# Reordering the first expert pair: routing ranks, the destination table and early gate/up work around PSUM bank 7

A Trainium2 kernel in raw Bass, reviewed for correctness before it was run.

## The reference

~~~python
import jax, jax.numpy as jnp
from jax import lax
import numpy as np
D_MODEL = 2048
BATCH = 1
SEQ = 256
DEPTH = 1
DEC_BATCH = 8
DEC_SEQ = 4
PAST_LEN = 2048
PAGE_SIZE = 128
D_MIX = D_MODEL
D_CONV = D_MIX // 2
D_POOL = D_MIX - D_CONV
CONV_HEADS = 8
CONV_WIDTH = 31
POOL_WINDOWS = (2, 4, 8, 16)
N_POOL_GROUPS = len(POOL_WINDOWS)
POOL_GROUP_DIM = D_POOL // N_POOL_GROUPS
POOL_MAX_W = max(POOL_WINDOWS)
N_EXPERT_GROUPS = 4
EXPERTS_PER_GROUP = 8
N_EXPERTS = N_EXPERT_GROUPS * EXPERTS_PER_GROUP
TOP_K_IN_GROUP = 2
D_EXPERT = 512
PROJ_COLS = 2 * D_CONV + D_POOL
EPS = 1e-6
kernel_name = "hymba_conv_pool_hiermoe_step"
def rmsnorm(x, g):
    xf = x.astype(jnp.float32)
    y = xf * lax.rsqrt(jnp.mean(xf * xf, axis=-1, keepdims=True) + EPS)
    return (y * g.astype(jnp.float32)).astype(x.dtype)
def layernorm(x, g, b):
    xf = x.astype(jnp.float32)
    mu = jnp.mean(xf, axis=-1, keepdims=True)
    var = jnp.mean(jnp.square(xf - mu), axis=-1, keepdims=True)
    y = (xf - mu) * lax.rsqrt(var + EPS)
    return (y * g.astype(jnp.float32) + b.astype(jnp.float32)).astype(x.dtype)
def conv_mixer(v, gate, buf, w_dw, b_dw, ln_g, ln_b):
    a = v * jax.nn.sigmoid(gate)
    ext = jnp.concatenate([buf.astype(a.dtype), a], axis=1)
    y = lax.conv_general_dilated(
        ext, w_dw[:, None, :], window_strides=(1,), padding='VALID',
        dimension_numbers=('NWC', 'WIO', 'NWC'), feature_group_count=D_CONV)
    y = layernorm(y + b_dw, ln_g, ln_b)
    return jax.nn.silu(y), ext[:, -(CONV_WIDTH - 1):]
def pool_mixer(u, buf, pos0, w_pool, pool_scale):
    B, T, _ = u.shape
    P = POOL_MAX_W - 1
    ext = jnp.concatenate([buf.astype(u.dtype), u], axis=1)
    c = jnp.cumsum(ext.astype(jnp.float32), axis=1)
    c = jnp.pad(c, ((0, 0), (1, 0), (0, 0)))
    pos = pos0 + jnp.arange(T, dtype=jnp.float32)
    means = []
    for g, w in enumerate(POOL_WINDOWS):
        sl = slice(g * POOL_GROUP_DIM, (g + 1) * POOL_GROUP_DIM)
        s = c[:, P + 1:P + 1 + T, sl] - c[:, P + 1 - w:P + 1 - w + T, sl]
        cnt = jnp.minimum(pos + 1.0, float(w))
        means.append(s / cnt[None, :, None])
    mean = jnp.concatenate(means, axis=-1)
    s = (mean - u.astype(jnp.float32)).astype(u.dtype)
    s = s.reshape(B, T, N_POOL_GROUPS, POOL_GROUP_DIM)
    out = jnp.einsum('btgc,gcd->btgd', s, w_pool).reshape(B, T, D_POOL) * pool_scale
    return out, ext[:, -P:]
def hier_moe(h, w_rg, b_rg, w_re, b_re, w_gate, w_up, w_down):
    B, T, D = h.shape
    hf = h.reshape(-1, D)
    N = hf.shape[0]
    glog = (hf @ w_rg).astype(jnp.float32) + b_rg.astype(jnp.float32)
    gprob = jax.nn.softmax(glog, axis=-1)
    g_sel = jnp.argmax(glog, axis=-1)
    p_g = jnp.take_along_axis(gprob, g_sel[:, None], axis=-1)
    elog = ((hf @ w_re).astype(jnp.float32) + b_re.astype(jnp.float32)).reshape(N, N_EXPERT_GROUPS, EXPERTS_PER_GROUP)
    elog_sel = jnp.take_along_axis(elog, g_sel[:, None, None], axis=1)[:, 0]
    top_v, top_i = lax.top_k(elog_sel, TOP_K_IN_GROUP)
    w_top = jax.nn.softmax(top_v, axis=-1) * p_g
    expert_id = g_sel[:, None] * EXPERTS_PER_GROUP + top_i
    gates = jnp.sum(jax.nn.one_hot(expert_id, N_EXPERTS, dtype=jnp.float32) * w_top[..., None], axis=1)
    y = jnp.zeros((N, D), jnp.float32)
    for e in range(N_EXPERTS):
        a = jax.nn.silu(hf @ w_gate[e]) * (hf @ w_up[e])
        y = y + gates[:, e:e + 1] * (a @ w_down[e]).astype(jnp.float32)
    return y.astype(h.dtype).reshape(B, T, D)
def layer(x, pos0, conv_buf, pool_buf, g_mix, w_in, w_dw, b_dw, ln_g, ln_b, w_pool, pool_scale, w_out,
          g_ffn, w_rg, b_rg, w_re, b_re, w_gate, w_up, w_down):
    h = rmsnorm(x, g_mix)
    p = h @ w_in
    v, gate, u = p[..., :D_CONV], p[..., D_CONV:2 * D_CONV], p[..., 2 * D_CONV:]
    yc, new_conv = conv_mixer(v, gate, conv_buf, w_dw, b_dw, ln_g, ln_b)
    yp, new_pool = pool_mixer(u, pool_buf, pos0, w_pool, pool_scale)
    x = x + jnp.concatenate([yc, yp], axis=-1) @ w_out
    x = x + hier_moe(rmsnorm(x, g_ffn), w_rg, b_rg, w_re, b_re, w_gate, w_up, w_down)
    return x, new_conv, new_pool
def setup_inputs(seed: int = 0) -> dict:
    key = jax.random.key(seed)
    ks = jax.random.split(key, 24)
    f = jnp.float32
    nrm = lambda k, shape, s: jax.random.normal(k, shape, f) * s
    return {
        "x_prompt": nrm(ks[0], (BATCH, SEQ, D_MODEL), 1.0),
        "x_sample": nrm(ks[1], (DEC_BATCH, DEC_SEQ, D_MODEL), 1.0),
        "state_conv": nrm(ks[2], (DEPTH, DEC_BATCH, CONV_WIDTH - 1, D_CONV), 0.5),
        "state_pool": nrm(ks[3], (DEPTH, DEC_BATCH, POOL_MAX_W - 1, D_POOL), 1.0),
        "g_mix": 1.0 + nrm(ks[4], (DEPTH, D_MODEL), 0.02),
        "w_in": nrm(ks[5], (DEPTH, D_MODEL, PROJ_COLS), D_MODEL ** -0.5),
        "w_dw": nrm(ks[6], (DEPTH, CONV_WIDTH, D_CONV), CONV_WIDTH ** -0.5),
        "b_dw": nrm(ks[7], (DEPTH, D_CONV), 0.02),
        "ln_g": 1.0 + nrm(ks[8], (DEPTH, D_CONV), 0.02),
        "ln_b": nrm(ks[9], (DEPTH, D_CONV), 0.02),
        "w_pool": nrm(ks[10], (DEPTH, N_POOL_GROUPS, POOL_GROUP_DIM, POOL_GROUP_DIM), POOL_GROUP_DIM ** -0.5),
        "pool_scale": 1.0 + nrm(ks[11], (DEPTH, D_POOL), 0.1),
        "w_out": nrm(ks[12], (DEPTH, D_MIX, D_MODEL), 0.5 * D_MIX ** -0.5),
        "g_ffn": 1.0 + nrm(ks[13], (DEPTH, D_MODEL), 0.02),
        "w_rg": nrm(ks[14], (DEPTH, D_MODEL, N_EXPERT_GROUPS), D_MODEL ** -0.5),
        "b_rg": nrm(ks[15], (DEPTH, N_EXPERT_GROUPS), 0.01),
        "w_re": nrm(ks[16], (DEPTH, D_MODEL, N_EXPERTS), D_MODEL ** -0.5),
        "b_re": nrm(ks[17], (DEPTH, N_EXPERTS), 0.01),
        "w_gate": nrm(ks[18], (DEPTH, N_EXPERTS, D_MODEL, D_EXPERT), D_MODEL ** -0.5),
        "w_up": nrm(ks[19], (DEPTH, N_EXPERTS, D_MODEL, D_EXPERT), D_MODEL ** -0.5),
        "w_down": nrm(ks[20], (DEPTH, N_EXPERTS, D_EXPERT, D_MODEL), D_EXPERT ** -0.5),
        "g_final": 1.0 + nrm(ks[21], (D_MODEL,), 0.02),
    }
def reference(x_prompt, x_sample, state_conv, state_pool, g_mix, w_in, w_dw, b_dw, ln_g, ln_b, w_pool,
              pool_scale, w_out, g_ffn, w_rg, b_rg, w_re, b_re, w_gate, w_up, w_down, g_final):
    xp, xs = x_prompt, x_sample
    conv_p, conv_s, pool_p, pool_s = [], [], [], []
    for l in range(DEPTH):
        wl = (g_mix[l], w_in[l], w_dw[l], b_dw[l], ln_g[l], ln_b[l], w_pool[l], pool_scale[l], w_out[l],
              g_ffn[l], w_rg[l], b_rg[l], w_re[l], b_re[l], w_gate[l], w_up[l], w_down[l])
        zc = jnp.zeros((xp.shape[0], CONV_WIDTH - 1, D_CONV), xp.dtype)
        zp = jnp.zeros((xp.shape[0], POOL_MAX_W - 1, D_POOL), xp.dtype)
        xp, ncp, npp = layer(xp, 0, zc, zp, *wl)
        xs, ncs, nps = layer(xs, PAST_LEN, state_conv[l], state_pool[l], *wl)
        conv_p.append(ncp); conv_s.append(ncs); pool_p.append(npp); pool_s.append(nps)
    y_prompt = rmsnorm(xp, g_final)
    y_sample = rmsnorm(xs, g_final)
    return (y_prompt, y_sample, jnp.stack(conv_p), jnp.stack(conv_s), jnp.stack(pool_p), jnp.stack(pool_s))
_drawn_inputs = setup_inputs
def setup_inputs(seed=0):
    import zlib
    import numpy as np
    out = dict(_drawn_inputs(seed))
    spreads = {}
    factors = {'ln_g': 3.552, 'b_rg': 68.228, 'g_final': 21.127, 'ln_b': 10.268, 'b_re': 6.452}
    for name, (base, spread) in spreads.items():
        noise = np.random.default_rng([zlib.crc32(name.encode()), seed]).standard_normal(out[name].shape)
        drawn = base * np.exp(spread * noise) if base else spread * noise
        out[name] = __import__('jax').numpy.asarray(drawn.astype(out[name].dtype))
    for name, factor in factors.items():
        out[name] = (out[name] * factor).astype(out[name].dtype)
    return out
~~~

## The kernel before

This version passed the check below.

Parts that the change does not touch are left out, as marked.

~~~python
import concourse.bass as bass
from concourse import mybir
from contextlib import ExitStack
F32 = mybir.dt.float32
I32 = mybir.dt.int32
ALU = mybir.AluOpType
ACT = mybir.ActivationFunctionType
AXX = mybir.AxisListType.X
P = 128
D = 2048
KT = D // P
SEQ, NSEQ, SLEN = 256, 8, 4
NS = NSEQ * SLEN
NTOK = SEQ + NS
TS = (128, 128, 32)
T0 = (0, 128, 256)
TT = len(TS)
LANDING = (2, 0, 1)
assert sum(TS) == NTOK and T0[2] == SEQ and TS[2] == NS
QC = D // 4
CT = 8
DC = CT * P
W, HC = 31, 30
PERC = 2 * W + 4
HP = 15
AEXT = HC + NTOK
ULINE = HP + SEQ + NSEQ * (HP + SLEN)
SM0 = HP + SEQ
NE, NG, EG = 32, 4, 8
FE = 512
NR = NG + NE
EPS = 1e-6
BIG = 1e30
BLK = 64
EARLY = 3
CAP = 64
OVP = (2 * NTOK // CAP + 1) // 2
PAIRS = NE // 2
NBLK = 2 * (PAIRS + OVP)
PAD = 4096
AWAKE_START = (7, 0, 0)
HISTB = (4, 6, 7, 5, 4, 6)
ROWB = (2, 3, 4, 0, 1)
SELB = (0, 1, 7, 0)
PARTB = ((0, 1, 6, 7), (4, 5, 2, 3))
GU_WORDS = KT * 2 * FE
WD_WORDS = (FE // P) * D
O_HT = 0
O_UL = O_HT + KT * NTOK
O_HIST = O_UL + CT * ULINE
O_ST = O_HIST + CT * NSEQ * HC
O_PROW = O_ST + CT * NTOK
O_AW = O_PROW + DC
O_HW = O_AW + 2 * AEXT
O_ACC = O_HW + 2 * NSEQ * (HC + SLEN)
O_VW = O_ACC + 2 * NTOK
O_SG = O_VW + 2 * NTOK
assert O_SG + 2 * NTOK <= GU_WORDS and CT * NTOK <= GU_WORDS - O_AW
O_MIX = GU_WORDS
O_WDR = O_MIX + CT * NTOK
O_WS = O_HIST
assert 4 * ULINE <= CT * NSEQ * HC
O_YC = O_MIX + KT * NTOK
O_AK = O_YC + CT * NTOK
AK = HC + NS
UK = HP + NS
O_UK = O_AK + CT * AK
# ... lines 68 to 70 left out
WSLOT = KT * 2 * P
class Chain:
    def __init__(self, engine, sem):
        self.engine, self.sem, self.base, self.n = engine, sem, 0, 0
    def step(self, ins):
        ins.then_inc(self.sem, 1)
        self.n += 1
# ... lines 78 to 86 left out
def hybrid_decoder_step(nc, x_prompt, x_sample, state_conv, state_pool, g_mix, w_in, w_dw, b_dw, ln_g, ln_b,
# ... lines 88 to 90 left out
    with ctx:
        def sb(name, shape, dt=F32):
            return ctx.enter_context(nc.sbuf_tensor(name, shape, dt))
        def sem(name):
            return ctx.enter_context(nc.semaphore(name))
        yexp_dram = nc.dram_tensor("expert_rows", [NTOK * 4, D // 2], F32).ap()
# ... lines 97 to 175 left out
        ps = [ctx.enter_context(nc.psum_tensor(f"bank{b}", [P, 512], F32)) for b in range(8)]
# ... lines 177 to 365 left out
        COL = 2 * P
        @block.sync
        def _(sp):
# ... lines 369 to 378 left out
            for c in range(4):
                sp.wait_ge(vg_mm if c < 2 else u_mm, 14 + 2 * c if c < 2 else 2 * c - 2)
                sp.dma_start(wsl[c % 2], win[:, :, 2 * DC + (3 - c) * COL:2 * DC + (4 - c) * COL]).then_inc(slot_in[c % 2], 16)
            sp.wait_ge(u_mm, 6)
# ... lines 383 to 387 left out
            def load_first(e):
                for g, src in ((0, wgate), (1, wup)):
                    w = src[:, bass.DynSlice(e, 1), 0:2, :].rearrange("p o k f -> p (o k f)")
                    sp.dma_start(wgu_first[:, g, :, :].rearrange("p k f -> p (k f)"), w).then_inc(first_in, 16)
            def load_wd_part(e, s, h, j):
                w = wdown[:, bass.DynSlice(e, 1), h, j, :].rearrange("p o d -> p (o d)")
# ... lines 394 to 423 left out
            def gate_up(e, n, s):
                for c in range(2):
                    sp.wait_ge(gu_used, 4 * n + 2 * c - 2)
                    for g in range(2):
                        load_gu(e, c, g, s)
            def gate_up_quarters(e, n, s):
                for c, k0, k1 in ((0, 2 * s, 4), (0, 4, 8), (1, 8, 12), (1, 12, 16)):
                    sp.wait_ge(gu_used, 4 * n - 4 + k1 // 4)
                    for g in range(2):
                        w = (wgate, wup)[g][:, e:e + 1, k0:k1, :].rearrange("p o k f -> p (o k f)")
                        sp.dma_start(wgu[:, c, g, k0 - 8 * c:k1 - 8 * c, :].rearrange("p k f -> p (k f)"), w).then_inc(quarter_in[k1 // 4 - 1], 16)
            def first_gate_up(e, n):
                sp.wait_ge(gu_used, 4 * n - 7)
                load_first(e)
            def down(e, n, s):
# ... lines 439 to 475 left out
            for s in range(2):
                sp.wait_ge(y_out[s], 16 * (PAIRS - s))
            sp.wait_ge(gu_used, 4 * (NE - 1) + 2)
            for t in range(2):
                for c in range(2):
                    sp.dma_start(yg[:, t, c, :], by_token[T0[t]:T0[t] + P, c * D:(c + 1) * D]).then_inc(yg_in[t][c], 16)
            sp.wait_ge(gu_used, 4 * NE)
            for c in range(2):
                for q in range(4):
# ... lines 485 to 497 left out
        def _(pe):
# ... lines 499 to 564 left out
            for cc in range(2):
                values_unscaled(cc, scale_rows if cc else None).then_inc(vg_mm, 1)
            taps_and_states()
            pe.wait_ge(slot_in[1], 16)
            for cc in range(2):
                dense(2 + cc, 1, cc, hT, each=hT_ready if cc == 0 else None).then_inc(vg_mm, 1)
            pe.wait_ge(v_evac, 2)
            with pe.Fori(1, 4) as g:
# ... lines 573 to 583 left out
            def pool_inputs(m):
                c, r = m % 2, m // 2
                pe.wait_ge(slot_in[c], 16 * (5 + r))
                if r == 0:
                    pe.wait_ge(v_evac if c == 0 else g_evac, CT)
                else:
                    pe.wait_ge(u_evac[c], 2)
                for cc in range(2):
                    if m == 3 and cc == 1:
                        pe.wait_ge(sq_ready, 1)
                        channel_sum(5, sqw[:, 0:2, :]).then_inc(sumsq_mm, 1)
                    dense(2 * c + cc, c, cc, hT, between=sum_of_channels if m == 2 and cc == 1 else None).then_inc(u_mm, 1)
            def sum_of_channels():
                pe.wait_ge(sum_ready, 1)
# ... lines 598 to 647 left out
            def square_sums(parts):
                for part in parts:
                    for t in range(TT):
                        pe.matmul(ps[7][0:TS[t], t:t + 1], part[:, T0[t]:T0[t] + TS[t]], ones[:, 0:1], start=False, stop=False)
            def first_squares():
                pe.matmul(ps[7][:, 0:TT], zero[:, :], ones[:, 0:TT], start=True, stop=False)
                pe.wait_ge(sq_added, KT // 2 - 1)
                pe.wait_ge(x1_squared, KT // 2)
                square_sums((sq_sum[:, 0, :], sq_sum[:, 1, :], sq_pair[1][:, 0, :]))
            def token_rows(i):
# ... lines 658 to 660 left out
                for q in range(4):
                    last = pe.transpose(ps[ROWB[i % len(ROWB)]][0:TS[t], q * P:(q + 1) * P],
                                        xTk[:, 4 * o + q, T0[t]:T0[t] + TS[t]], ident[:, :])
                last.then_inc(row_mm, 1)
            for n in range(KT):
                a = 1 - n % 4 // 2
                if n % 2 == 0:
                    pe.wait_ge(slot_in[a], 16 * (n // 4) + (16 * 7 if a else 16 * 8))
                if n >= 2:
                    pe.wait_ge(x1_ready[n % 2], n // 2)
# ... lines 671 to 674 left out
                elif n > 1:
                    dense(n % 2, a, n % 2, mixT, between=first_squares if n == KT - 1 else None).then_inc(o_mm, 1)
                if n >= 2 and n % 2 == 0:
                    router(n // 2 - 1)
# ... lines 679 to 681 left out
            square_sums((sq_pair[1][:, 1, :],))
            pe.matmul(ps[7][:, 0:TT], zero[:, :], ones[:, 0:TT], start=False, stop=True).then_inc(norm_mm, 1)
            token_rows(1)
            pe.wait_ge(both_ready, 1)
            pe.wait_ge(logT_ready, 1)
            for t in range(TT):
                last = pe.matmul(ps[6][0:TS[t], t * NR:(t + 1) * NR], logT[:, T0[t]:T0[t] + TS[t]], both[0:BLK + NR, :], start=True, stop=True)
            last.then_inc(logit_mm, 1)
            for i in range(2, 6):
                token_rows(i)
            def ranks(bank, at, n, picks):
                pe.matmul(ps[bank][:, at:at + TT * n], earlier[:, :], picks, start=True, stop=False)
                for b in range(TT - 1):
                    last = pe.matmul(ps[bank][:, at + (b + 1) * n:at + TT * n].rearrange("p (t e) -> p t e", e=n), ones[:, :],
                                     picks[:, b:b + 1, :].to_broadcast([P, TT - 1 - b, n]), start=False, stop=(b == TT - 2))
                return last
            pe.wait_ge(first_pick, 1)
            ranks(7, 0, 2, picked[:, :, :]).then_inc(first_rank_mm, 1)
            for i in range(6, 4 * TT):
                token_rows(i)
            def all_ranks():
                pe.wait_ge(pick_ready, 1)
                ranks(6, 0, NE, rc[:, :, :]).then_inc(rank_mm, 1)
                for b in range(TT):
                    last = pe.matmul(ps[5][:, 0:NE], ones[0:TS[b], :], rc[0:TS[b], b, :], start=(b == 0), stop=(b == TT - 1))
                last.then_inc(rank_mm, 1)
            pe.wait_ge(row_evac, 4 * TT)
            pe.wait_ge(rest_zero, 2)
            def select(m, b):
                if b == 0:
                    if isinstance(m, int) and m == 0:
                        pe.wait_ge(first_hot, 1)
                    else:
                        pe.wait_ge(hot_ready, m)
                if b == 3:
                    pe.wait_ge(xgT_ready, 4 * m + 1)
                for k in range(4 * b, 4 * b + 4):
                    for t in range(TT):
                        last = pe.matmul(ps[SELB[b]][:, (k % 4) * P:(k % 4 + 1) * P], x1r[:, t, k * P:(k + 1) * P], hot[:, t, :],
                                         start=(t == 0), stop=(t == TT - 1))
                last.then_inc(xgT_mm, 1)
            def rows_by_gate_up(s, k0, k1):
                for k in range(k0, k1):
                    w = wgu_first[:, :, k, :] if s == 1 and k < 2 else wgu[:, k // 8, :, k % 8, :]
                    for h in range(2):
                        mm = pe.matmul(ps[4 + s][BLK * h:BLK * (h + 1), :], xgT[:, k, BLK * s:BLK * (s + 1)],
                                       w[:, :, 256 * h:256 * (h + 1)], start=(k == 0), stop=(k == KT - 1))
                return mm
            def pair(i, first=False, ahead=True, last=False, over=False):
                for s in range(2):
                    n = 2 * i + s
                    for c in range(4):
                        if first and s == 0:
                            for b in ((0, 1), (), (2, 3), ())[c]:
                                select(0, b)
                            if c == 0:
                                all_ranks()
                        if s == 0:
                            pe.wait_ge(xgT_ready, 4 * i + c + 1)
                        if last:
                            pe.wait_ge(quarter_in[c], 32 * s + 32 * EARLY + 32)
                        elif isinstance(n, int) and 0 < n <= EARLY:
                            pe.wait_ge(quarter_in[c], 32 * n)
                        elif c % 2 == 0:
                            if isinstance(n, int) and n == 0:
                                pe.wait_ge(gu_in[c // 2], 32)
                            else:
                                pe.wait_ge(gu_in[c // 2], 32 * n - 32 * EARLY + (-32 if over else 32))
                        if s == 1 and c == 0 and not last:
                            pe.wait_ge(first_in, 32 * i + 32)
                        rows_by_gate_up(s, 2 if last and s == 1 and c == 0 else 4 * c, 4 * c + 4).then_inc(gu_used, 1)
                    if first and s == 1:
                        pe.wait_ge(dst_ready, 2)
                    if ahead:
                        for b in ((0,), (1, 2, 3))[s] if first else (2 * s, 2 * s + 1):
                            select(i + 1, b)
                    if last and s == 0:
                        pe.wait_ge(last_ready, 1)
                        for t in range(TT):
                            ins = pe.transpose(ps[7][:, T0[t]:T0[t] + TS[t]], last_hot[0][0:TS[t], t, :], ident[0:TS[t], 0:TS[t]])
                        ins.then_inc(last_mm, 1)
                        pe.wait_ge(first_in, 32 * i + 32)
                        rows_by_gate_up(1, 0, 2)
                    pe.wait_ge(a_ready, n + 1)
                    for j in range(2):
                        mm = pe.transpose(ps[6][:, j * P:(j + 1) * P], a_sb[:, j * P:(j + 1) * P], ident[:, :])
                    mm.then_inc(at_mm, 1)
                    pe.wait_ge(aT_ready, n + 1)
                    def down(q, m):
                        half, j = q // 2, q % 2
                        for h in range(2):
                            mm = pe.matmul(ps[2 + m][BLK * h:BLK * (h + 1), :],
                                           aT[:, j * P + BLK * half:j * P + BLK * (half + 1)],
                                           wdn[s][half][:, j * D + 1024 * h + 512 * m:j * D + 1024 * h + 512 * (m + 1)],
                                           start=(q == 0), stop=(q == 3))
                        return mm
                    if last and s == 1:
                        for m in range(2):
                            for q in range(4):
                                if m == 0 and q % 2 == 0:
                                    pe.wait_ge(wd_in[s][q // 2], 16 * i + 32)
                                mm = down(q, m)
                                if m == 1:
                                    mm.then_inc(wd_used, 1)
                                elif q == 3:
                                    mm.then_inc(last_down, 1)
                    else:
                        for q in range(4):
                            if q % 2 == 0:
                                pe.wait_ge(wd_in[s][q // 2], 16 * i + 32)
                            down(q, 0)
                            down(q, 1).then_inc(wd_used, 1)
                    if first and s == 0:
                        pe.wait_ge(oh_ready, 1)
                        for c in range(2 * TT):
                            mm = pe.matmul(ps[7][:, 0:2 * NBLK].rearrange("p (v s) -> p v s", v=2), ohw[0:TS[c % TT], c, :],
                                           tables[0:TS[c % TT], :, c, :], start=(c == 0), stop=(c == 2 * TT - 1))
                        mm.then_inc(tab_mm, 1)
            pair(0, first=True)
            pair(1)
            with pe.Fori(2, PAIRS - 1) as i:
                pair(i)
            pe.wait_ge(over_ready, 1)
            n_over = pe.value_load(eid_i[0:1, 2 * OVP:2 * OVP + 1], min_val=0, max_val=2 * OVP)
            pair(PAIRS - 1, ahead=False, last=True)
            with pe.If(n_over > 0):
                with pe.Fori(0, OVP) as j:
                    for b in range(4):
                        select(PAIRS + j, b)
                    pair(PAIRS + j, ahead=False, over=True)
                pe.wait_ge(y1_ready, NE + 2 * OVP)
            pe.wait_ge(lastT_ready, 1)
            for t in range(2):
                if t == 1:
                    pe.wait_ge(act_over, 1)
                for m in range(2):
# ... lines 818 to 835 left out
        def _(act):
# ... lines 837 to 839 left out
            act.wait_ge(const_ready, 2)
            act.activation(ssp[:, 0:1], ones[:, 0:1], ACT.Sqrt)
            for i, t in enumerate(LANDING):
                if i == TT - 1:
                    act.wait_ge(pvT_mm, 1)
                    act.copy(pvT[:, :], ps[7][:, 0:64]).then_inc(pvT_ready, 1)
                for b in range(4):
                    act.wait_ge(xT_mm, 4 * i + b + 1)
                    act.copy(xTk[:, 4 * b:4 * b + 4, T0[t]:T0[t] + TS[t]],
                             ps[b][:, 0:4 * TS[t]].rearrange("p (k t) -> p k t", k=4)).then_inc(xT_ready, 1)
            act.wait_ge(act_in, 1)
            act.activation(sq[:, :], va[:, :], ACT.Sqrt).then_inc(sqrt_done, 1)
# ... lines 852 to 927 left out
            def token_rows(i):
                o, t = i // TT, i % TT
                act.wait_ge(row_mm, i + 1)
                act.copy(x1r[0:TS[t], t, :].rearrange("r (k p) -> r k p", k=KT)[:, :, 32 * o:32 * o + 32],
                         ps[ROWB[i % len(ROWB)]][0:TS[t], :].rearrange("r (p k) -> r k p", k=KT)).then_inc(row_evac, 1)
            for n in range(KT // 2 - 1):
                token_square(n, 0, 2)
# ... lines 935 to 948 left out
            def residual_in_order():
                for t in range(2):
                    act.copy(x1n[:, t, :].rearrange("r (p k) -> r p k", k=KT), x1p[:, t, :, :]).then_inc(x1n_ready, 1)
            def pair(i, first=False, last=False):
                for s in range(2):
                    n = 2 * i + s
                    if last and s == 1:
                        residual_in_order()
                    else:
                        act.wait_ge(ysb_free[s], i + 1)
                    act.wait_ge(gu_used, 4 * n + 4)
                    act.activation(sl_sb[:, :], ps[4 + s][:, 0:256], ACT.Silu).then_inc(sl_ready, 1)
                    act.wait_ge(at_mm, n + 1)
                    act.copy(aT[:, :], ps[6][:, 0:256]).then_inc(aT_ready, 1)
# ... lines 963 to 979 left out
            with act.If(n_over > 0):
                with act.Fori(0, OVP) as j:
                    pair(PAIRS + j)
                residual_in_order()
            act.activation(preload[:, :], ones[:, 0:1], ACT.Sqrt).then_inc(act_over, 1)
            def root(n, a, b):
                act.wait_ge(act_in, 5 + n)
                act.activation(sq[:, a:b], va[:, a:b], ACT.Sqrt).then_inc(sqrt_done, 1)
            for t in range(2):
                for c, to in ((0, ss), (1, ssp)):
                    act.wait_ge(part_added, 4 * t + 4 if c else 4 * t + 3)
                    act.activation(yg[:, t, 1, c * (D // 2):(c + 1) * (D // 2)], yg[:, t, 0, c * (D // 2):(c + 1) * (D // 2)],
                                   ACT.Square, accum_out=to[:, t:t + 1]).then_inc(act_chain, 1)
# ... lines 993 to 1002 left out
        def _(dve):
# ... lines 1004 to 1109 left out
            for t in range(TT):
                ch.step(dve.scalar_tensor_tensor(out=lg[0:TS[t], t, :], in0=ps[6][0:TS[t], t * NR:(t + 1) * NR], scalar=rs[0:TS[t], t:t + 1],
                                                 in1=bias[0:TS[t], :], op0=ALU.mult, op1=ALU.add))
            dve.wait_ge(dve_chain, ch.n)
            gl = lg[:, :, 0:NG]
            def over(a, n):
                return a.to_broadcast([P, TT, n])
            mine, rivals = lg[:, :, NG:NG + 2], lg[:, :, NG:NG + EG]
            ch.step(dve.tensor_reduce(g1[:, :, :], gl, AXX, ALU.max))
            link(dve.tensor_tensor(beats[:, :, :, :], rivals[:, :, None, :].to_broadcast([P, TT, 2, EG]),
                                   mine[:, :, :, None].to_broadcast([P, TT, 2, EG]), ALU.is_gt))
            ch.step(dve.tensor_tensor(beats[:, :, 1, 1:2], mine[:, :, 0:1], mine[:, :, 1:2], ALU.is_equal))
            link(dve.tensor_tensor(g2[:, :, :], gl[:, :, 0:1], g1[:, :, :], ALU.is_equal))
            link(dve.tensor_reduce(picked[:, :, :], beats[:, :, :, :], AXX, ALU.add))
# ... lines 1124 to 1130 left out
            iota32 = iof[:, None, 0:NE].to_broadcast([P, TT, NE])
            def first(onehot, values, top, tmp, n, iota, mark=ALU.is_equal):
                link(dve.tensor_tensor(tmp, values, over(top, n), ALU.is_equal))
                link(dve.scalar_tensor_tensor(out=tmp, in0=tmp, scalar=-64.0, in1=iota, op0=ALU.mult, op1=ALU.add))
                link(dve.tensor_reduce(ix[:, :, :], tmp, AXX, ALU.min))
                link(dve.scalar_tensor_tensor(out=onehot, in0=iota, scalar=-64.0, in1=over(ix[:, :, :], n), op0=ALU.add, op1=mark))
            first(r4c[:, :, :], gl, g1[:, :, :], r4d[:, :, :], NG, iota4, mark=ALU.not_equal)
            dve.wait_ge(first_rank_mm, 1)
            ch.step(dve.tensor_copy(first_rank[:, :, :].rearrange("p t e -> p (t e)"), ps[7][:, 0:2 * TT]))
            link(dve.tensor_tensor(picked[:, :, :], picked[:, :, :], rs[:, :, None].to_broadcast([P, TT, 2]), ALU.mult))
            for e in range(2):
# ... lines 1142 to 1145 left out
            link(dve.scalar_tensor_tensor(out=sel[:, :, :].rearrange("p t (g e) -> p t g e", g=NG),
                                          in0=r4c[:, :, :, None].to_broadcast([P, TT, NG, EG]), scalar=-BIG,
                                          in1=lg[:, :, NG:NR].rearrange("p t (g e) -> p t g e", g=NG), op0=ALU.mult, op1=ALU.add))
            link(dve.tensor_reduce(m1[:, :, :], sel[:, :, :], AXX, ALU.max))
            first(oh1[:, :, :], sel[:, :, :], m1[:, :, :], ra[:, :, :], NE, iota32)
            link(dve.scalar_tensor_tensor(out=sel[:, :, :].rearrange("p t e -> p (t e)"), in0=oh1[:, :, :].rearrange("p t e -> p (t e)"),
                                          scalar=-2 * BIG, in1=sel[:, :, :].rearrange("p t e -> p (t e)"), op0=ALU.mult, op1=ALU.add))
            link(dve.tensor_reduce(m2[:, :, :], sel[:, :, :], AXX, ALU.max))
            dve.tensor_tensor(dl[:, :, :], m2[:, :, :], m1[:, :, :], ALU.subtract).then_inc(act_in, 1)
            first(oh2[:, :, :], sel[:, :, :], m2[:, :, :], ra[:, :, :], NE, iota32)
            link(dve.tensor_tensor(rc[:, :, :], oh1[:, :, :], oh2[:, :, :], ALU.add))
            dve.sem_inc(pick_ready, 1)
            slots = iof[:, None, 0:P].to_broadcast([P, TT, P])
            def one_hot(m):
                dve.tensor_scalar(slot[:, :, :], slot[:, :, :], float(-P), None, ALU.add).then_inc(key_ready, 1)
                dve.wait_ge(key_ready, m)
                for c, dst in ((0, hot0), (1, hot)):
                    dve.tensor_tensor(dst, slots, slot[:, c, :][:, :, None].to_broadcast([P, TT, P]), ALU.is_equal).then_inc(hot_chain, 1)
                dve.wait_ge(hot_chain, 3 * m - 1)
                dve.tensor_tensor(hot, hot, hot0, ALU.add).then_inc(hot_chain, 1)
                dve.wait_ge(hot_chain, 3 * m)
                dve.tensor_tensor(hot, hot, rs[:, :, None].to_broadcast([P, TT, P]), ALU.mult).then_inc(hot_ready, 1)
            def inputs(m, b):
                dve.wait_ge(xgT_mm, 4 * m + b + 1)
                dve.tensor_tensor(xgT[:, 4 * b:4 * b + 4, :], ps[SELB[b]][:, :].rearrange("p (k s) -> p k s", k=4),
                                  gfp[:, 4 * b:4 * b + 4, None].to_broadcast([P, 4, P]), ALU.mult).then_inc(xgT_ready, 1)
            dve.wait_ge(gfp_in, 16)
            for b in range(2):
                inputs(0, b)
            dve.wait_ge(rank_mm, 1)
            def take(v):
                ch.step(dve.tensor_tensor(rc[:, :, :], v, oh1[:, :, :], ALU.mult))
                link(dve.tensor_tensor(rc2[:, :, :], v, oh2[:, :, :], ALU.mult))
                ch.step(dve.tensor_reduce(slot[:, 0, :], rc[:, :, :], AXX, ALU.add))
                link(dve.tensor_reduce(slot[:, 1, :], rc2[:, :, :], AXX, ALU.add))
            ch.step(dve.tensor_copy(rk_i[:, 0:TT * NE], ps[6][:, 0:TT * NE]))
            ch.step(dve.tensor_copy(rank[:, :, :].rearrange("p t e -> p (t e)"), ps[6][:, 0:TT * NE]))
            dve.wait_ge(rank_mm, 2)
            link(dve.tensor_scalar(rk_i[:, TT * NE:], ps[5][:, 0:NE], -1.0, 0.0, ALU.add, ALU.max))
            link(dve.tensor_scalar(rk_i[:, :], rk_i[:, :], CAP.bit_length() - 1, None, ALU.logical_shift_right))
            link(dve.tensor_copy(rq[:, :, :].rearrange("p t e -> p (t e)"), rk_i[:, :]))
            rb, nov = rq[:, 0:TT, :], rq[:, TT, :]
            src, at, sh = nov, 0, 1
            while sh < NE:
                ch.step(dve.tensor_copy(cs[:, at, 0:sh], src[:, 0:sh]))
                link(dve.tensor_tensor(cs[:, at, sh:NE], src[:, sh:NE], src[:, 0:NE - sh], ALU.add))
                src, at, sh = cs[:, at, :], 1 - at, 2 * sh
            incl = src
            link(dve.tensor_tensor(cnt[:, :], incl, nov, ALU.subtract))
            link(dve.scalar_tensor_tensor(out=cnt[:, :], in0=cnt[:, :], scalar=float(NE - 1), in1=iof[:, 0:NE], op0=ALU.add, op1=ALU.subtract))
            link(dve.tensor_tensor(ra[:, :, :], rb, cnt[:, None, :].to_broadcast([P, TT, NE]), ALU.add))
            link(dve.scalar_tensor_tensor(out=ra[:, :, :], in0=rb, scalar=0.0, in1=ra[:, :, :], op0=ALU.is_gt, op1=ALU.mult))
            ch.step(dve.tensor_tensor(ra[:, :, :], ra[:, :, :], iota32, ALU.add))
            link(dve.scalar_tensor_tensor(out=rc[:, :, :], in0=rb, scalar=-float(CAP), in1=rank[:, :, :], op0=ALU.mult, op1=ALU.add))
            link(dve.scalar_tensor_tensor(out=ra[:, :, :], in0=ra[:, :, :], scalar=float(BLK), in1=rc[:, :, :], op0=ALU.mult, op1=ALU.add))
            take(ra[:, :, :])
            C6 = 2 * TT
            ch.step(dve.tensor_copy(slot_i[:, :], slot[:, :, :].rearrange("p c t -> p (c t)")))
            for b in range(2, 4):
                inputs(0, b)
            one_hot(1)
            def results_table():
                dve.wait_ge(exp_done, 2)
                link(dve.tensor_reduce(g2[:, :, :], r4b[:, :, :], AXX, ALU.add))
                link(dve.reciprocal(pg[:, :, :], g2[:, :, :]))
                link(dve.tensor_scalar(den[:, :, :], ex[:, :, :], 1.0, None, ALU.add))
                link(dve.reciprocal(den[:, :, :], den[:, :, :]))
                w0, w1 = wt[:, 0, :][:, :, None], wt[:, 1, :][:, :, None]
                link(dve.tensor_tensor(w0, den[:, :, :], pg[:, :, :], ALU.mult))
                ch.step(dve.tensor_tensor(w1, w0, ex[:, :, :], ALU.mult))
                dve.wait_ge(dve_chain, ch.n)
                ch.step(dve.tensor_scalar(cut_i[:, 0:C6], slot_i[:, :], BLK - 1, None, ALU.bitwise_and))
                link(dve.tensor_scalar(cut_i[:, C6:], slot_i[:, :], BLK.bit_length() - 1, None, ALU.logical_shift_right))
                link(dve.tensor_copy(cut[:, :, :].rearrange("p c o -> p (c o)"), cut_i[:, :]))
                place, blk = cut[:, 0:C6, :], cut[:, C6:, :]
                ch.step(dve.tensor_tensor(ohb, iof[:, None, 0:NBLK].to_broadcast([P, C6, NBLK]), blk.to_broadcast([P, C6, NBLK]), ALU.is_equal))
                link(dve.tensor_tensor(ohw[:, :, 0:BLK], iof[:, None, 0:BLK].to_broadcast([P, C6, BLK]), place.to_broadcast([P, C6, BLK]), ALU.is_equal))
                ch.step(dve.tensor_copy(ohw[:, :, BLK:P], ohw[:, :, 0:BLK]))
                link(dve.tensor_tensor(ohg, ohb, wt[:, :, :].rearrange("p c t -> p (c t)")[:, :, None].to_broadcast([P, C6, NBLK]), ALU.mult))
                link(dve.tensor_tensor(ohb, ohb, cdst[:, :, :].rearrange("p c t -> p (c t)")[:, :, None].to_broadcast([P, C6, NBLK]), ALU.mult))
                dve.sem_inc(oh_ready, 1)
                dve.wait_ge(tab_mm, 1)
                dve.tensor_copy(wslot[:, :], ps[7][:, NBLK:2 * NBLK]).then_inc(dst_ready, 1)
                dve.tensor_scalar(dst_i[:, :], ps[7][:, 0:NBLK], half[:, :], float(PAD), ALU.add, ALU.add).then_inc(dst_ready, 1)
            def rest_of_routing():
                link(dve.tensor_tensor(ecmp[:, :, :], incl[:, None, :].to_broadcast([P, 2 * OVP, NE]),
                                       iof[:, 0:2 * OVP, None].to_broadcast([P, 2 * OVP, NE]), ALU.is_le))
                link(dve.tensor_reduce(eid[:, :, :], ecmp[:, :, :], AXX, ALU.add))
                ch.step(dve.tensor_scalar(eid_i[:, 0:2 * OVP], eid[:, :, :].rearrange("p j o -> p (j o)"), float(NE - 1), None, ALU.min))
                dve.wait_ge(dve_chain, ch.n)
                dve.tensor_copy(eid_i[:, 2 * OVP:2 * OVP + 1], incl[:, NE - 1:NE]).then_inc(over_ready, 1)
                link(dve.tensor_scalar(io_i[:, :], io_i[:, :], NS - 1, None, ALU.bitwise_and))
# ... lines 1238 to 1252 left out
                dve.wait_ge(act_in, 5 + n)
                rsqrt(va[:, a:b], sq[:, a:b], rs[:, a:b], tn[:, a:b], 4 + n)
            def gain(t, d0, d1):
                dve.scalar_tensor_tensor(out=yg[:, t, 0, d0:d1], in0=yg[:, t, 0, d0:d1], scalar=rs[:, t:t + 1], in1=gfin[:, d0:d1],
                                         op0=ALU.mult, op1=ALU.mult).then_inc(out_ready, 1)
            def last_one_hot():
                link(dve.tensor_scalar(key[:, :, :], slot[:, :, :], float(BLK), None, ALU.add))
                for c in range(2):
                    link(dve.tensor_tensor(last_hot[c][:, :, 0:BLK], iof[:, None, 0:BLK].to_broadcast([P, TT, BLK]),
                                           key[:, c, :][:, :, None].to_broadcast([P, TT, BLK]), ALU.is_equal))
                link(dve.tensor_tensor(last_hot[0][:, :, 0:BLK], last_hot[0][:, :, 0:BLK], last_hot[1][:, :, 0:BLK], ALU.add))
                dve.tensor_copy(last_hot[0][:, :, BLK:P], last_hot[0][:, :, 0:BLK]).then_inc(last_ready, 1)
                link(dve.memset(lastP, 0.0))
            def pair(i, first=False, ahead=True, last=False):
                for s in range(2):
                    n = 2 * i + s
                    if last and s == 0:
                        last_one_hot()
                    dve.wait_ge(sl_ready, n + 1)
                    dve.tensor_tensor(a_sb[:, :].rearrange("p (j f) -> p f j", j=2), sl_sb[:, :].rearrange("p (f j) -> p f j", j=2),
                                      ps[4 + s][:, 256:512].rearrange("p (f j) -> p f j", j=2), ALU.mult).then_inc(a_ready, 1)
                    if first and s == 0:
                        results_table()
                        dve.wait_ge(dst_ready, 2)
                    if ahead and s == 1:
                        for b in range(4):
                            inputs(i + 1, b)
                        one_hot(i + 2)
                    if last and s == 0:
                        dve.wait_ge(last_mm, 1)
                        ch.step(dve.tensor_copy(lastT, ps[7][:, 0:NTOK]))
                        for h in range(2):
                            for m in range(2):
                                q = 2 * h + m
                                ch.step(dve.tensor_copy(lastP[BLK * h:BLK * (h + 1), m, NS * q:NS * (q + 1)], ps[7][BLK * h:BLK * (h + 1), SEQ:NTOK]))
                        dve.wait_ge(dve_chain, ch.n)
                        dve.sem_inc(lastT_ready, 1)
                    if not (last and s == 1):
                        dve.wait_ge(wd_used, 4 * n + 4)
                        dve.tensor_scalar(ysb[:, s, 512:1024], ps[3][:, :], dyn(wslot, n, 1), None, ALU.mult).then_inc(y1_ready, 1)
            pair(0, first=True)
            rest_of_routing()
            with dve.Fori(1, PAIRS - 1) as i:
# ... lines 1296 to 1299 left out
            with dve.If(n_over > 0):
                with dve.Fori(0, OVP) as j:
                    for b in range(4):
                        inputs(PAIRS + j, b)
                    one_hot(PAIRS + j + 1)
                    pair(PAIRS + j, ahead=False)
# ... lines 1306 to 1318 left out
            gain(0, 0, D)
            ch.step(mean_square(1))
            dve.wait_ge(total_mm, 1)
            link(dve.tensor_scalar(va[:, 2:3], ps[1][:, 2:3], 1.0 / D, EPS, ALU.mult, ALU.add))
# ... lines 1323 to 1330 left out
        def _(pool):
# ... lines 1332 to 1338 left out
            link(pool.memset(lg[:, :, :], 0.0))
            pool.memset(ones[:, :], 1.0).then_inc(const_ready, 1)
            link(pool.memset(aw[:, :, 0:HC], 0.0))
            link(pool.memset(uline[:, :, 0:HP], 0.0))
# ... lines 1343 to 1416 left out
            def scatter(i, last=False, over=False):
                for s in range(2):
# ... lines 1419 to 1423 left out
                    if not (isinstance(i, int) and i == 0):
                        pool.wait_ge(y_out[s], 16 * i - 16 * (s if over else 0))
                    pool.sem_inc(ysb_free[s], 1)
                    if isinstance(i, int) and i == 0:
# ... lines 1428 to 1447 left out
_INS = ["x_prompt", "x_sample", "state_conv", "state_pool", "g_mix", "w_in", "w_dw", "b_dw", "ln_g", "ln_b", "w_pool",
        "pool_scale", "w_out", "g_ffn", "w_rg", "b_rg", "w_re", "b_re", "w_gate", "w_up", "w_down", "g_final"]
_OUTS = [(1, SEQ, D), (NSEQ, SLEN, D), (1, 1, HC, DC), (1, NSEQ, HC, DC), (1, 1, HP, DC), (1, NSEQ, HP, DC)]
def kernel(**inputs):
# ... lines 1452 to 1457 left out
    for name in _INS:
        a = _np.ascontiguousarray(inputs[name])
        arrays[f"in_{name}_dram"] = a
        args.append(nc.dram_tensor(f"in_{name}_dram", a.shape, _mybir.dt.from_np(a.dtype), kind="ExternalInput").ap())
    for i, shape in enumerate(_OUTS):
        args.append(nc.dram_tensor(f"out_{i}_dram", shape, _mybir.dt.float32, kind="ExternalOutput").ap())
# ... lines 1464 to 1467 left out
~~~

## The change

The change takes routing bookkeeping off the critical path of the first expert pair. All four token-selection blocks and the gate/up products of expert 0 now run first, and DVE forms expert 0's activation before it turns to ranks and slots. The rank and count matmuls move to bank 7. That frees bank 5 for the first two k-steps of expert 1, which PE starts early, and bank 6 for the activation transpose. The destination table moves into the second expert's gate/up stream, so its DVE preparation overlaps with PE work.

~~~diff
--- before.py
+++ after.py
@@ -700,11 +700,11 @@
             for i in range(6, 4 * TT):
                 token_rows(i)
             def all_ranks():
                 pe.wait_ge(pick_ready, 1)
-                ranks(6, 0, NE, rc[:, :, :]).then_inc(rank_mm, 1)
+                ranks(7, 0, NE, rc[:, :, :]).then_inc(rank_mm, 1)
                 for b in range(TT):
-                    last = pe.matmul(ps[5][:, 0:NE], ones[0:TS[b], :], rc[0:TS[b], b, :], start=(b == 0), stop=(b == TT - 1))
+                    last = pe.matmul(ps[7][:, TT * NE:(TT + 1) * NE], ones[0:TS[b], :], rc[0:TS[b], b, :], start=(b == 0), stop=(b == TT - 1))
                 last.then_inc(rank_mm, 1)
             pe.wait_ge(row_evac, 4 * TT)
             pe.wait_ge(rest_zero, 2)
             def select(m, b):
@@ -726,17 +726,21 @@
                     for h in range(2):
                         mm = pe.matmul(ps[4 + s][BLK * h:BLK * (h + 1), :], xgT[:, k, BLK * s:BLK * (s + 1)],
                                        w[:, :, 256 * h:256 * (h + 1)], start=(k == 0), stop=(k == KT - 1))
                 return mm
+            def table():
+                pe.wait_ge(oh_ready, 1)
+                for c in range(2 * TT):
+                    mm = pe.matmul(ps[7][:, 0:2 * NBLK].rearrange("p (v s) -> p v s", v=2), ohw[0:TS[c % TT], c, :],
+                                   tables[0:TS[c % TT], :, c, :], start=(c == 0), stop=(c == 2 * TT - 1))
+                mm.then_inc(tab_mm, 1)
             def pair(i, first=False, ahead=True, last=False, over=False):
                 for s in range(2):
                     n = 2 * i + s
                     for c in range(4):
                         if first and s == 0:
-                            for b in ((0, 1), (), (2, 3), ())[c]:
+                            for b in ((0, 1), (2,), (3,), ())[c]:
                                 select(0, b)
-                            if c == 0:
-                                all_ranks()
                         if s == 0:
                             pe.wait_ge(xgT_ready, 4 * i + c + 1)
                         if last:
                             pe.wait_ge(quarter_in[c], 32 * s + 32 * EARLY + 32)
@@ -746,15 +750,22 @@
                             if isinstance(n, int) and n == 0:
                                 pe.wait_ge(gu_in[c // 2], 32)
                             else:
                                 pe.wait_ge(gu_in[c // 2], 32 * n - 32 * EARLY + (-32 if over else 32))
-                        if s == 1 and c == 0 and not last:
+                        begun = (first or last) and s == 1 and c == 0
+                        if s == 1 and c == 0 and not begun:
                             pe.wait_ge(first_in, 32 * i + 32)
-                        rows_by_gate_up(s, 2 if last and s == 1 and c == 0 else 4 * c, 4 * c + 4).then_inc(gu_used, 1)
+                        rows_by_gate_up(s, 2 if begun else 4 * c, 4 * c + 4).then_inc(gu_used, 1)
+                        if first and s == 1 and c == 1:
+                            table()
                     if first and s == 1:
                         pe.wait_ge(dst_ready, 2)
+                    if first and s == 0:
+                        all_ranks()
+                        pe.wait_ge(first_in, 32)
+                        rows_by_gate_up(1, 0, 2)
                     if ahead:
-                        for b in ((0,), (1, 2, 3))[s] if first else (2 * s, 2 * s + 1):
+                        for b in ((), (0, 1, 2, 3))[s] if first else (2 * s, 2 * s + 1):
                             select(i + 1, b)
                     if last and s == 0:
                         pe.wait_ge(last_ready, 1)
                         for t in range(TT):
@@ -790,14 +801,8 @@
                             if q % 2 == 0:
                                 pe.wait_ge(wd_in[s][q // 2], 16 * i + 32)
                             down(q, 0)
                             down(q, 1).then_inc(wd_used, 1)
-                    if first and s == 0:
-                        pe.wait_ge(oh_ready, 1)
-                        for c in range(2 * TT):
-                            mm = pe.matmul(ps[7][:, 0:2 * NBLK].rearrange("p (v s) -> p v s", v=2), ohw[0:TS[c % TT], c, :],
-                                           tables[0:TS[c % TT], :, c, :], start=(c == 0), stop=(c == 2 * TT - 1))
-                        mm.then_inc(tab_mm, 1)
             pair(0, first=True)
             pair(1)
             with pe.Fori(2, PAIRS - 1) as i:
                 pair(i)
@@ -1169,20 +1174,25 @@
                 dve.wait_ge(xgT_mm, 4 * m + b + 1)
                 dve.tensor_tensor(xgT[:, 4 * b:4 * b + 4, :], ps[SELB[b]][:, :].rearrange("p (k s) -> p k s", k=4),
                                   gfp[:, 4 * b:4 * b + 4, None].to_broadcast([P, 4, P]), ALU.mult).then_inc(xgT_ready, 1)
             dve.wait_ge(gfp_in, 16)
-            for b in range(2):
+            for b in range(4):
                 inputs(0, b)
+            def activate(n, s):
+                dve.wait_ge(sl_ready, n + 1)
+                dve.tensor_tensor(a_sb[:, :].rearrange("p (j f) -> p f j", j=2), sl_sb[:, :].rearrange("p (f j) -> p f j", j=2),
+                                  ps[4 + s][:, 256:512].rearrange("p (f j) -> p f j", j=2), ALU.mult).then_inc(a_ready, 1)
+            activate(0, 0)
             dve.wait_ge(rank_mm, 1)
             def take(v):
                 ch.step(dve.tensor_tensor(rc[:, :, :], v, oh1[:, :, :], ALU.mult))
                 link(dve.tensor_tensor(rc2[:, :, :], v, oh2[:, :, :], ALU.mult))
                 ch.step(dve.tensor_reduce(slot[:, 0, :], rc[:, :, :], AXX, ALU.add))
                 link(dve.tensor_reduce(slot[:, 1, :], rc2[:, :, :], AXX, ALU.add))
-            ch.step(dve.tensor_copy(rk_i[:, 0:TT * NE], ps[6][:, 0:TT * NE]))
-            ch.step(dve.tensor_copy(rank[:, :, :].rearrange("p t e -> p (t e)"), ps[6][:, 0:TT * NE]))
+            ch.step(dve.tensor_copy(rk_i[:, 0:TT * NE], ps[7][:, 0:TT * NE]))
+            ch.step(dve.tensor_copy(rank[:, :, :].rearrange("p t e -> p (t e)"), ps[7][:, 0:TT * NE]))
             dve.wait_ge(rank_mm, 2)
-            link(dve.tensor_scalar(rk_i[:, TT * NE:], ps[5][:, 0:NE], -1.0, 0.0, ALU.add, ALU.max))
+            link(dve.tensor_scalar(rk_i[:, TT * NE:], ps[7][:, TT * NE:(TT + 1) * NE], -1.0, 0.0, ALU.add, ALU.max))
             link(dve.tensor_scalar(rk_i[:, :], rk_i[:, :], CAP.bit_length() - 1, None, ALU.logical_shift_right))
             link(dve.tensor_copy(rq[:, :, :].rearrange("p t e -> p (t e)"), rk_i[:, :]))
             rb, nov = rq[:, 0:TT, :], rq[:, TT, :]
             src, at, sh = nov, 0, 1
@@ -1200,10 +1210,8 @@
             link(dve.scalar_tensor_tensor(out=ra[:, :, :], in0=ra[:, :, :], scalar=float(BLK), in1=rc[:, :, :], op0=ALU.mult, op1=ALU.add))
             take(ra[:, :, :])
             C6 = 2 * TT
             ch.step(dve.tensor_copy(slot_i[:, :], slot[:, :, :].rearrange("p c t -> p (c t)")))
-            for b in range(2, 4):
-                inputs(0, b)
             one_hot(1)
             def results_table():
                 dve.wait_ge(exp_done, 2)
                 link(dve.tensor_reduce(g2[:, :, :], r4b[:, :, :], AXX, ALU.add))
@@ -1267,11 +1275,10 @@
                 for s in range(2):
                     n = 2 * i + s
                     if last and s == 0:
                         last_one_hot()
-                    dve.wait_ge(sl_ready, n + 1)
-                    dve.tensor_tensor(a_sb[:, :].rearrange("p (j f) -> p f j", j=2), sl_sb[:, :].rearrange("p (f j) -> p f j", j=2),
-                                      ps[4 + s][:, 256:512].rearrange("p (f j) -> p f j", j=2), ALU.mult).then_inc(a_ready, 1)
+                    if not (first and s == 0):
+                        activate(n, s)
                     if first and s == 0:
                         results_table()
                         dve.wait_ge(dst_ready, 2)
                     if ahead and s == 1:
~~~

## The check

The check is the build for the chip, then a run in the instruction-level simulator with its race detector on. The run must end, and the outputs must be finite and agree with the reference within bounds. The ways it can end:

A. it passes
B. a data race: two accesses to the same memory (SBUF, PSUM or DRAM) that nothing orders, a PSUM bank conflict among them
C. a semaphore race: a wait that different increments can meet, or an increment or clear that is not ordered with a wait and can change what the wait sees
D. deadlock or hang: instructions wait on each other for ever, whether the build finds the cycle, the simulator stops, or the run times out
E. NaN or inf turns up in an output or on the way
F. wrong values: finite, but they differ from the reference by more than the check allows
G. a read of memory that was never written or still holds another tile's data, or an access out of bounds
H. the build refuses the kernel: no space, an operand or instruction that the hardware rules do not allow, or a check of the builder such as low-precision accumulation
I. the chip stops the program with an error

## The review, before the run

**Bank 7, in PE order.**
- `select(0, 2)` now comes at c == 1, before the `pick_ready` wait. The older DVE read of bank 7, the `first_rank` copy, is closed by the linked steps after it. It precedes `xgT_ready` 1, which PE awaits at c == 0. Safe.
- `all_ranks()` follows c == 3, where PE has waited for `xgT_ready` 4. DVE has therefore finished reading block 2 from bank 7. Safe.
- `table()` waits for `oh_ready`. DVE raises that after linked steps which follow every rank and count read. Safe.
- `select(1, 2)` comes after `pe.wait_ge(dst_ready, 2)`, so both table reads are complete. Safe.

**Inside `all_ranks`: the place that deserves least trust.** PE writes the ranks to `ps[7][:, 0:96]` and raises `rank_mm` to 1. It then writes three count matmuls to `ps[7][:, TT * NE:(TT + 1) * NE]`, columns 96 to 127, and raises `rank_mm` to 2.

DVE still does `dve.wait_ge(rank_mm, 1)`, then two `tensor_copy` reads of `ps[7][:, 0:TT * NE]`. Only afterwards does it execute `dve.wait_ge(rank_mm, 2)`. Nothing orders those two reads with the count matmuls.

In the old code the ranks were in bank 6 and the counts in bank 5, so the early wait was harmless. Now both are in bank 7 on all 128 partitions. The Trainium skill's "PSUM — Partial Sum Buffer" says a TensorE write and a VectorE read of one bank and quadrant collide even at disjoint columns. Column separation therefore does not help.

**Does `activate(0, 0)` order it?** No. It waits for `sl_ready` 1, which ACT raises after `gu_used` 4. PE raises `gu_used` 4 before `all_ranks`, so this chain says nothing about the counts.

Time gives no cover either. A Silu over 256 columns plus a DVE product over 256 is somewhat under a microsecond. Six fp32 matmuls, most with a fresh stationary operand, take a comparable time. DVE can arrive just as `rank_mm` becomes 1. Waiting for 2 before the copies would close it.

**Other banks.**
- Bank 5: `rows_by_gate_up(1, 0, 2)` opens the group with k == 0. c == 0 continues at k = 2 with start false, and no other write comes between.
- Bank 6: the activation transpose follows `a_ready`, long after the logits were read.
- Bank 0: `select(1, 0)` follows `xgT_ready` 4, and `select(1, 3)` waits for 5.

**Counts.**
- `gu_used` still rises four times per expert. The early two k-steps add none, and they precede the increment to 5 that lets `wgu_first` be refilled (4·3 − 7 = 5).
- `first_in` 32 is still awaited once for pair 0.
- `xgT_ready` reaches 4 from the four `inputs(0, b)`, and `xgT_ready` 3 and 4 no longer come after DVE's work on the ranks.
- `a_ready` and `sl_ready` are used once per expert, because pair 0 skips its own `activate`.

**Deadlock.**
- `pick_ready` precedes all the inputs.
- `oh_ready` needs `rank_mm` 2 and `exp_done`, not PE's second expert.
- `dst_ready` needs `table()`, which PE reaches after `aT_ready` 1 and the n = 1 weights.
- The hidden SP code must issue the first `load_first` without waiting for `wd_used`. Its `gu_used` formula suggests that it does.

**Buffers.**
- `rc` is overwritten only after `rank_mm` 2.
- `hot` is rewritten by `one_hot(1)` after `xgT_mm` 4.
- `a_sb` for n = 1 is written after `wd_used` 4, which follows its transposes.
- Hidden aliases of `sl_sb` or `a_sb` with routing scratch are a small remaining risk, since both are now written before the ranks are processed.

**Shapes and numerics.** 96 + 32 = 128 columns fit a bank, and the table uses 84. The count's start clears written-bits but not the rank data. Values are unchanged.

Chances: A 14%, B 74%, C 2%, D 4%, E 1%, F 2%, G 1%, H 1%, I 1%.

Forecast: B.

## The result

The version failed with a data race.

~~~text
PsumBankConflict: PSUM bank conflict (core 0): DVE READ(bank7) and the earlier PE WRITE(bank7) both use PSUM bank 7, partitions 0-31, and nothing orders them: the earlier instruction is PE instruction #937 and engine DVE is only synchronized with PE instructions through #935. Two engines may not access one 2048-byte PSUM bank within the same 32-partition quadrant at the same time, reads included and whether or not their bytes overlap (here partitions 0-127 on PE and 0-127 on DVE): the bank is one single-ported RAM per partition and the hardware does not arbitrate. On trn2 the NEFF runs to completion and NRT reports TRAINIUM_NC_ERROR_TYPE_PSUM_COLLISION (NRT_EXEC_COMPLETED_WITH_ERR, code 1004), a colliding read can return corrupted data and a colliding Activation or DVE write is mostly dropped; measured for every pairing of a PE write, an Activation read or write and a DVE read or write in one block, clean across quadrants and across banks. Order the two with a semaphore wait, or put them on different banks. (neuron-cc's scheduler fences such pairs, in a pass concourse does not run; Tile serializes the accesses to each PSUM bank.)
Prior Instruction I-1478 :  PE Matmult out=[dt.float32@bank7_set+96:[[512, 128], [1, 32]]] in=[dt.float32@rc_set+32:[[96, 128], [1, 32]], dt.float32@ones_set:[[128, 128], [1, 128]]] start_tensor_calc=False stop_tensor_calc=False tile_size=(128, 128) tile_position=(0, 0) 
Current Instruction I-3338 : DVE TensorCopy wait:S[rank_mm]>=1 out=[dt.int32@rk_i_set:[[128, 128], [1, 96]]] in=[dt.float32@bank7_set:[[512, 128], [1, 96]]]  update:S[dve_chain]++1
~~~

## The repair

A later version passed the same check. Against the failing version:

~~~diff
--- before.py
+++ after.py
@@ -697,19 +697,19 @@
                 return last
             pe.wait_ge(first_pick, 1)
             ranks(7, 0, 2, picked[:, :, :]).then_inc(first_rank_mm, 1)
             for i in range(6, 4 * TT):
                 token_rows(i)
             def all_ranks():
                 pe.wait_ge(pick_ready, 1)
                 ranks(7, 0, NE, rc[:, :, :]).then_inc(rank_mm, 1)
                 for b in range(TT):
-                    last = pe.matmul(ps[7][:, TT * NE:(TT + 1) * NE], ones[0:TS[b], :], rc[0:TS[b], b, :], start=(b == 0), stop=(b == TT - 1))
+                    last = pe.matmul(ps[1][:, 0:NE], ones[0:TS[b], :], rc[0:TS[b], b, :], start=(b == 0), stop=(b == TT - 1))
                 last.then_inc(rank_mm, 1)
             pe.wait_ge(row_evac, 4 * TT)
             pe.wait_ge(rest_zero, 2)
             def select(m, b):
                 if b == 0:
                     if isinstance(m, int) and m == 0:
                         pe.wait_ge(first_hot, 1)
                     else:
                         pe.wait_ge(hot_ready, m)
@@ -1185,19 +1185,19 @@
             dve.wait_ge(rank_mm, 1)
             def take(v):
                 ch.step(dve.tensor_tensor(rc[:, :, :], v, oh1[:, :, :], ALU.mult))
                 link(dve.tensor_tensor(rc2[:, :, :], v, oh2[:, :, :], ALU.mult))
                 ch.step(dve.tensor_reduce(slot[:, 0, :], rc[:, :, :], AXX, ALU.add))
                 link(dve.tensor_reduce(slot[:, 1, :], rc2[:, :, :], AXX, ALU.add))
             ch.step(dve.tensor_copy(rk_i[:, 0:TT * NE], ps[7][:, 0:TT * NE]))
             ch.step(dve.tensor_copy(rank[:, :, :].rearrange("p t e -> p (t e)"), ps[7][:, 0:TT * NE]))
             dve.wait_ge(rank_mm, 2)
-            link(dve.tensor_scalar(rk_i[:, TT * NE:], ps[7][:, TT * NE:(TT + 1) * NE], -1.0, 0.0, ALU.add, ALU.max))
+            link(dve.tensor_scalar(rk_i[:, TT * NE:], ps[1][:, 0:NE], -1.0, 0.0, ALU.add, ALU.max))
             link(dve.tensor_scalar(rk_i[:, :], rk_i[:, :], CAP.bit_length() - 1, None, ALU.logical_shift_right))
             link(dve.tensor_copy(rq[:, :, :].rearrange("p t e -> p (t e)"), rk_i[:, :]))
             rb, nov = rq[:, 0:TT, :], rq[:, TT, :]
             src, at, sh = nov, 0, 1
             while sh < NE:
                 ch.step(dve.tensor_copy(cs[:, at, 0:sh], src[:, 0:sh]))
                 link(dve.tensor_tensor(cs[:, at, sh:NE], src[:, sh:NE], src[:, 0:NE - sh], ALU.add))
                 src, at, sh = cs[:, at, :], 1 - at, 2 * sh
             incl = src
~~~

## Which parts matter

Each of these was run through the same check:

- only the part of the repair at lines 706 to 706 (from `last = pe.matmul(ps[7][:, TT * NE:(TT + 1) * NE], ones[0:TS[b], :], rc`) of the failing version: passed the check
- only the part of the repair at lines 1194 to 1194 (from `link(dve.tensor_scalar(rk_i[:, TT * NE:], ps[7][:, TT * NE:(TT + 1) * `) of the failing version: failed with a data race, as before

## Why

**The lines.** `all_ranks()` raises `rank_mm` twice. `ranks(7, 0, NE, rc[:, :, :]).then_inc(rank_mm, 1)` raises it after three matmuls into columns 0 to 95 of bank 7. The loop that follows then writes three count matmuls into `ps[7][:, TT * NE:(TT + 1) * NE]`, columns 96 to 127 of the same bank, and only the third raises `rank_mm` to 2.

DVE was left with its old waits on `rank_mm`. After `dve.wait_ge(rank_mm, 1)` it executes the two `tensor_copy` reads of `ps[7][:, 0:TT * NE]`. `dve.wait_ge(rank_mm, 2)` comes only after them. The two reads are thus ordered behind the ranks but not behind the counts.

**The message.** The earlier instruction is PE #937. It writes `bank7_set+96` and reads `rc_set+32`, an offset of one 32-column step, with start and stop both false. That is the count matmul for b = 1. DVE is synchronized through #935, which fits the last rank matmul, with #936 as the b = 0 count.

The DVE instruction is a TensorCopy into `rk_i_set` with `wait:S[rank_mm]>=1`, the first of the two copies. The columns are disjoint, but both sides use partitions 0 to 127 of bank 7, and the rule goes by bank and quadrant. The old code used the same early wait safely, because ranks were in bank 6 and counts in bank 5.

`activate(0, 0)` does not order the pair. It follows `gu_used` 4, which PE raises before it enters `all_ranks()`.

**The repair.** Line 706 sends the counts to `ps[1][:, 0:NE]`. That line alone passed the check, so it is what removes the conflict. It is a real cure for it: no PE write to bank 7 now falls between the rank matmuls and the copies. The next one in code order is `table()`, behind `oh_ready`, which DVE raises after its reads.

Bank 1 is free at that point. Its earlier reader, `inputs(0, 1)`, is finished, because PE has waited for `xgT_ready` 4. Its next writer in pair 0, `select(1, 1)`, comes after `pe.wait_ge(dst_ready, 2)`. DVE reads the counts behind `rank_mm` 2.

Line 1194 makes DVE read the counts from bank 1. Alone it failed as before, since the count matmuls still wrote bank 7. It plays no part in the race, but the program needs it to be right. With line 706 alone, DVE reads columns 96 to 127 of bank 7, which no count matmul writes any more.

**Why line 706 alone could pass.** In the code, those columns last held output of `select(0, 2)`, so they are written. If that output is the gathered rows scaled by `rs`, its size cannot exceed about sqrt(2048), or 45. One less than that, shifted right by `CAP.bit_length() - 1`, which is 6, is 0.

The true count also gives 0 whenever an expert has at most 64 tokens. That variant would therefore agree with the reference wherever no expert overflows. This is an inference: the lines that build the first `hot` are left out and the counts were not printed. A pass of that variant is not proof that it is correct.

**Another repair.** Keeping both results in bank 7 and moving `dve.wait_ge(rank_mm, 2)` ahead of the copies would order the reads, at the price of a slightly later start for DVE. Not run.

The message shows one finding in the failing version. Since the full repair changes nothing else and passed, nothing shown points to a second fault.

## On a chip

Yes, when the accesses overlap in time: the Trainium skill's "PSUM — Partial Sum Buffer" reports that a matmul write against a VectorE read in one bank and quadrant raises a collision error with status 1004, even at disjoint columns, and that the colliding read mostly returns wrong data. Here the spoiled data would be the ranks, from which the token slots are computed. Whether the two overlap in a given run depends on timing that nothing shown measures.

## The review in hindsight

The review named the fault and chose the right letter. The deciding step was to treat the two values of `rank_mm` as two separate promises: "Nothing orders those two reads with the count matmuls." It then compared old and new banks and saw why the early wait had been harmless.

It also tested a step newly placed before the reads that might have supplied an order, `activate(0, 0)`, and traced its chain back to `gu_used` 4, which precedes `all_ranks`. The tool's message confirms the pair, down to the wait on `rank_mm` 1.

One step was weaker than it looked. "Six fp32 matmuls, most with a fresh stationary operand, take a comparable time" rests on no figure, and the conclusion did not need it: the missing order was enough. Its suggested cure, a wait for 2 before the copies, is sound by the code but was not run.

## What to carry to other kernels

When two results that used separate PSUM banks are packed into one, look again at every wait that lets a reader start after the first result. Such a wait may have been safe only because the second write went elsewhere, as here; disjoint columns do not separate a PE write from a VectorE read in one bank and quadrant. When a result is moved, move writer and reader together: here moving only the writer passed the check while the reader still pointed at columns that the counts no longer filled.
